# A change to a kernel

A Trainium2 kernel in raw Bass. Each change is traced through the code before it is run; then its result is given, and at the end why.

## The inputs

From the reference program:

~~~python
D_MODEL = 1024
BATCH = 1
SEQ = 1024
DEPTH = 2
MIX_WIDTH = D_MODEL
RWKV_WIDTH = MIX_WIDTH // 2
RWKV_HEAD = 64
RWKV_HEADS = RWKV_WIDTH // RWKV_HEAD
W_LORA = 64
A_LORA = 64
G_LORA = 128
LRU_WIDTH = MIX_WIDTH - RWKV_WIDTH
LRU_BLOCKS = 8
LRU_BLOCK = LRU_WIDTH // LRU_BLOCKS
LRU_CONV = 4
LRU_C = 8.0
S5_WIDTH = MIX_WIDTH
S5_GROUP = 16
S5_GROUPS = S5_WIDTH // S5_GROUP
S5_STATE = 64
D_FF = 2816
FFN_CONV = 3
NORM_EPS = 1e-6
GN_EPS = 64e-5
N_EVEN = (DEPTH + 1) // 2
N_ODD = DEPTH // 2
RWKV_SHIFT_COLS = 3 * RWKV_WIDTH + W_LORA + A_LORA + G_LORA
EVEN_IN_COLS = RWKV_SHIFT_COLS + 2 * LRU_WIDTH
kernel_name = "hybrid_rwkv7_rglru_s5_convffn"
~~~

The reference program's inputs, by name, type and shape:

~~~text
x: float32 [1, 1024, 1024]
e_norm_g: float32 [1, 1024]
e_w_in: float32 [1, 1024, 2816]
e_mu: float32 [1, 1792]
e_w0: float32 [1, 512]
e_w2: float32 [1, 64, 512]
e_a0: float32 [1, 512]
e_a2: float32 [1, 64, 512]
e_g2: float32 [1, 128, 512]
e_k_k: float32 [1, 512]
e_k_a: float32 [1, 512]
e_r_k: float32 [1, 8, 64]
e_ln_w: float32 [1, 512]
e_ln_b: float32 [1, 512]
e_conv_w: float32 [1, 4, 512]
e_conv_b: float32 [1, 512]
e_gate_a_w: float32 [1, 8, 64, 64]
e_gate_a_b: float32 [1, 512]
e_gate_x_w: float32 [1, 8, 64, 64]
e_gate_x_b: float32 [1, 512]
e_lru_lambda: float32 [1, 512]
e_w_out: float32 [1, 1024, 1024]
o_norm_g: float32 [1, 1024]
o_w_in: float32 [1, 1024, 1024]
o_A_re: float32 [1, 64, 64]
o_A_im: float32 [1, 64, 64]
o_log_dt: float32 [1, 64]
o_B_re: float32 [1, 64, 64, 16]
o_B_im: float32 [1, 64, 64, 16]
o_C_re: float32 [1, 64, 16, 64]
o_C_im: float32 [1, 64, 16, 64]
o_D: float32 [1, 1024]
o_w_glu: float32 [1, 1024, 2048]
f_norm_g: float32 [2, 1024]
f_w_up: float32 [2, 1024, 5632]
f_conv_w: float32 [2, 3, 5632]
f_conv_b: float32 [2, 5632]
f_w_down: float32 [2, 2816, 1024]
final_norm_g: float32 [1024]
~~~

## The kernel

This version passes the check below. Parts that the changes do not touch are left out, as marked.

~~~python
import math
from contextlib import ExitStack
import concourse.bass as bass
from concourse import mybir
F32 = mybir.dt.float32
F32R = mybir.dt.float32r
ALU = mybir.AluOpType
ACT = mybir.ActivationFunctionType
P = 128
D_MODEL = 1024
SEQ = 1024
HALF = 512
DT = D_MODEL // P
RW = 512
RT = RW // P
# ... lines 16 to 24 left out
CH = 128
# ... lines 26 to 45 left out
def trunk(nc, io, out):
# ... lines 47 to 52 left out
    def sb(scope, name, shape, dt=F32):
        return scope.enter_context(nc.sbuf_tensor(name, shape, dt))
# ... lines 55 to 63 left out
        def wait(self):
            self.eng.wait_ge(self.sem, self.loop + self.n)
# ... lines 66 to 83 left out
        def wait(self, eng, name, i, k=1, back=0):
            eng.wait_ge(sem(f"{self.tag}_{name}"), i * self.per[name] + ((2 - back) * self.per[name] + k))
        def up(self, ins, name):
            ins.then_inc(sem(f"{self.tag}_{name}"), 1)
# ... lines 88 to 108 left out
    class Dense:
# ... lines 110 to 125 left out
        def take_hi(self, act, kt, pair, par, first=0, end=None, held=0):
            pair, par = ((pair + (first + par) // 2), (first + par) % 2) if first else (pair, par)
            for k, n in self.chunks(kt)[first:end]:
                act.wait_ge(w_loaded[par], pair * 16 + 16)
                act.wait_ge(w_used, pair * 2 + (par + 1) - held)
                nc.scalar.copy(self.hi[:, par, 0:n, :], self.raw[:, par, 0:n, :]).then_inc(w_hi_done, 1)
                pair, par = (pair + 1, 0) if par else (pair, 1)
        def take_lo(self, pool, kt, pair, par, first=0, end=None):
            pair, par = ((pair + (first + par) // 2), (first + par) % 2) if first else (pair, par)
            for k, n in self.chunks(kt)[first:end]:
                pool.wait_ge(w_hi_done, pair * 2 + (par + 1))
                pool.tensor_tensor(self.lo[:, par, 0:n, :], self.raw[:, par, 0:n, :],
                                   self.hi[:, par, 0:n, :].bitcast(F32), op=ALU.subtract).then_inc(w_lo_done, 1)
# ... lines 139 to 165 left out
    EV = 22
# ... lines 167 to 169 left out
    P_EVEN_AT = nc.sbuf_base - 4 * EV * SEQ
# ... lines 171 to 173 left out
    TOP_AT = P_EVEN_AT + 4 * 43968
    unscale = nc.alloc_sbuf_tensor_at("unscale", [P, 1], F32, offset=TOP_AT - 32)
    head_ones = nc.alloc_sbuf_tensor_at("head_ones", [P, P], F32, offset=TOP_AT)
    centre = nc.alloc_sbuf_tensor_at("centre", [P, P], F32, offset=TOP_AT + 4 * P)
    mid = nc.alloc_sbuf_tensor_at("mid", [P, RT], F32, offset=TOP_AT - 64)
    mid_scale = nc.alloc_sbuf_tensor_at("mid_scale", [P, 2, RT], F32, offset=TOP_AT - 96)
    end_scale = nc.alloc_sbuf_tensor_at("end_scale", [P, 2, RT], F32, offset=TOP_AT - 128)
    ones, lora_x, sig_g = (nc.alloc_sbuf_tensor_at(n, [P, CH], F32, offset=TOP_AT - 128 - 4 * CH * (k + 1))
                           for k, n in enumerate(("r_ones", "lora_x", "sig_g")))
    w_in = io["e_w_in"].rearrange("a (k p) n -> (a p) k n", p=P)
    names = ("decay", "logsum", "grow", "a", "kk", "ksq", "k2", "rk")
    flat_temps = p_even[:, 18:22, :].rearrange("p c t -> p (c t)")
    T = {n: flat_temps[:, HALF * k:HALF * (k + 1)].rearrange("p (i t) -> p i t", i=RT)
         for k, n in enumerate(names)}
    y_sq = T["ksq"]
    y_last, norm_last = T["grow"], T["a"]
    B_TOK, K_TOK, V_TOK = 0, 1, 2
    EYE = 6 * RT + 1
    SUM_SCALE = 65536.0
    R7 = Rounds("r", {
        "act": {"lora_in": 3, "sigmoid": 2, "ksq": 1, "roots": 2, "g_kept": 1, "exps": 4, "turned_kept": 3,
                "x0": 7, "xt0": 6, "akv": 2, "sa": 2, "y": 1, "y_sq": 2},
        "pe": {"lora": 3, "k_sum": 1, "bonus_sum": 1, "turned": 3, "a_ps": 8, "mx_ps0": 6, "mx_ps1": 6,
               "x_ps0": 13, "x_ps1": 13, "res_ps0": 2, "res_ps1": 2, "akv_ps": 1, "sa_ps": 2, "s_ps": 1,
               "y_ps": 1, "yc_ps": 1, "y_sum": 1},
        "dve": {"biased": 2, "logsum": 4, "mids": 1, "k2": 2, "k_floor": 1, "y_floor": 1, "kk": 1, "zr": 2,
                "ends": 1, "bonus": 1, "a_kept": 8, "first": 4, "mx0": 6, "mx1": 6, "x1": 7, "xt1": 6, "res0": 1, "res1": 1,
                "x_t0": 1, "x_t1": 1, "state_mid": 1, "state": 2, "gn": 1},
        "pool": {"v_now": 1, "a_zb": 2, "a_less": 2, "kk_raw": 1, "centred": 2, "rk": 2, "bk": 3, "first_t": 2, "out": 4},
    })
    last_chunk = NCH - 1
    start, wait, up = R7.start, R7.wait, R7.up
    def per_channel(name):
        return prm[:, COL[name]:COL[name] + RT].unsqueeze(2).to_broadcast([P, RT, CH])
    def over_tokens(ap, n=CH):
        return ap.unsqueeze(2).to_broadcast([P, RT, n])
    def tokens(first, n, c):
        return p_even[:, first:first + n, bass.ds(c * CH, CH)]
    def tt(out_, a, b, op):
# ... lines 213 to 220 left out
    def lora_codes_pe(pe, c):
        pe.wait_ge(lora_loaded, 96 if c else 48)
        wait(pe, "lora_in", c, 2)
        wait(pe, "turned_kept", c, 3, back=1)
        for i in range(RT):
            for k in range(2):
                rows = slice(k * HEAD, (k + 1) * HEAD)
                last = nc.tensor.matmul(prep_ps[k][:, i * CH:(i + 1) * CH], lora_w[rows, i * P:(i + 1) * P],
                                        lora_x[rows, :], start=True, stop=True)
                if i == RT - 1:
                    up(last, "lora")
    def lora_gate_pe(pe, c):
        wait(pe, "lora_in", c, 3)
        wait(pe, "biased", c, 1)
        up(product4(prep_ps[0], lambda i: lora_g[:, i * P:(i + 1) * P], lambda i: sig_g[:, :]), "lora")
    def head_sums(bank, sq):
        return nc.tensor.matmul(bank[:, :], head_ones[:, :], sq, start=True, stop=True)
    def k_sum_pe(pe, c):
        wait(pe, "ksq", c)
        wait(pe, "biased", c, 2)
        up(head_sums(prep_ps[1], T["ksq"]), "k_sum")
    def bonus_pe(pe, c):
        wait(pe, "rk", c, 2)
        wait(pe, "g_kept", c)
        up(nc.tensor.matmul(prep_ps[0][:, :], head_ones[:, :], T["rk"], start=True, stop=True), "bonus_sum")
    def centre_pe(pe, c):
        wait(pe, "y", c)
        if isinstance(c, int) and c == last_chunk - 1:
            wait(pe, "turned_kept", c + 1, 2)
        else:
            wait(pe, "k_floor", c + 2)
        up(nc.tensor.matmul(prep_ps[1][:, :], centre[:, :], y_c[:, :, :], start=True, stop=True), "yc_ps")
    def y_sum_pe(pe, c):
        wait(pe, "y_sq", c, 2)
        up(head_sums(prep_ps[1], y_sq[:, :, :]), "y_sum")
    def turn_pe(pe, c, s, n):
        src = (b_t[:, s, :, :], k_t[:, s, :, :], v_now[:, :, :])[n]
        if n == B_TOK:
            if c:
                wait(pe, "bonus", c)
            wait(pe, "bk", c, 3 if c else 2)
        if n == K_TOK:
            wait(pe, "kk", c)
            wait(pe, "bk", c, 1 if c else 3)
        if n == V_TOK:
            wait(pe, "turned_kept", c, 1)
            wait(pe, "v_now", c)
        bank = prep_ps[n % 2]
# ... lines 269 to 271 left out
    def scores_pe(pe, c, s, n):
        src = b_t if n < 2 else k_t
        if n == 0:
            wait(pe, "zr", c, 2)
            wait(pe, "bk", c, 3 if c else 2)
# ... lines 277 to 308 left out
    def grow_pe(pe, c, k):
        for g in range(2):
            wait(pe, f"x{g}", c, k)
            if k == 1:
                wait(pe, "a_zb", c, g + 1)
                wait(pe, "a_kept", c, 4 if g == 0 else 6)
            for i in range(RT):
                last = beside_zeros(banks[g][0], i, a_zb[g][:, i, :], X_AT[g] + i, start=i == 0, stop=i == RT - 1)
# ... lines 317 to 321 left out
    def close_pe(pe, c, k):
        for g in range(2):
            wait(pe, f"mx{g}", c, k)
            if k == 1:
                wait(pe, "first_t", c, g + 1)
# ... lines 327 to 331 left out
    def refine_pe(pe, c, s):
        for g in range(2):
            wait(pe, f"x{g}", c, LEVELS)
            wait(pe, "a_less", c, g + 1)
# ... lines 336 to 392 left out
    def codes_act(act, c):
        wait(act, "lora", c, 3, back=1)
        up(nc.scalar.activation(lora_x[0:HEAD, :], p_even[0:HEAD, 12, bass.ds(c * CH, CH)], ACT.Tanh), "lora_in")
        up(nc.scalar.activation(lora_x[HEAD:P, :], p_even[HEAD:P, 12, bass.ds(c * CH, CH)], ACT.Copy), "lora_in")
        up(nc.scalar.activation(sig_g[:, :], p_even[:, 13, bass.ds(c * CH, CH)], ACT.Sigmoid), "lora_in")
    def sigmoids_act(act, c):
        wait(act, "biased", c, 1)
        up(nc.scalar.activation(T["decay"], T["decay"], ACT.Sigmoid), "sigmoid")
        wait(act, "biased", c, 2)
        up(nc.scalar.activation(T["a"], T["a"], ACT.Sigmoid), "sigmoid")
    def square_act(act, c):
        wait(act, "kk_raw", c)
# ... lines 405 to 407 left out
        up(nc.scalar.activation(T["ksq"], T["kk"], ACT.Square), "ksq")
    def gate_act(act, c):
        wait(act, "k2", c, 2)
        wait(act, "lora", c, 3)
        up(nc.scalar.activation(tokens(4, RT, c), psum4(prep_ps[0]), ACT.Copy), "g_kept")
    def exps_act(act, c, s, k):
        if k == 0:
            wait(act, "centred", c, 1)
            wait(act, "state_mid", c, back=2)
            up(nc.scalar.activation(mid_scale[:, s, :], mid[:, :], ACT.Exp, scale=-EXP_MINUS_HALF), "exps")
            up(nc.scalar.activation(T["grow"], T["logsum"], ACT.Exp, scale=EXP_MINUS_HALF), "exps")
        else:
            wait(act, "centred", c, 2)
            up(nc.scalar.activation(T["decay"], T["decay"], ACT.Exp, scale=-EXP_MINUS_HALF), "exps")
            up(nc.scalar.activation(T["logsum"], T["logsum"], ACT.Exp, scale=-EXP_MINUS_HALF), "exps")
    def logs_act(act, c, first=0, n=2):
# ... lines 424 to 428 left out
        up(nc.scalar.activation(tile_, tile_, ACT.Ln, scale=SUM_SCALE), "roots")
    def roots_act(act, c, first=0, n=2):
        tile_ = norms[:, first:first + n, :, :]
        wait(act, "roots", c, 1)
        up(nc.scalar.activation(tile_, tile_, ACT.Exp, scale=-0.5, bias=unscale[:, 0:1]), "roots")
    def centred_act(act, c, last=False):
# ... lines 435 to 438 left out
        up(nc.scalar.activation(y_c[:, :, :], psum4(prep_ps[1]), ACT.Copy), "y_sq")
        up(nc.scalar.activation(y_sq[:, :, :], psum4(prep_ps[1]), ACT.Square), "y_sq")
    def turn_act(act, c, n):
        wait(act, "turned", c, n + 1)
        wait(act, ("s_ps", "s_ps", "y_ps")[n], c, back=1)
        up(nc.scalar.copy(by_token[:, n, :], prep_ps[n % 2][:, :]), "turned_kept")
    def level_act(act, c, k):
        wait(act, "x_ps0", c, 2 * k if k else 1)
        up(nc.scalar.copy(x_inv[0][:, :, :], psum4(banks[0][1])), "x0")
        if k:
            wait(act, "x_ps0", c, 2 * k + 1)
            up(nc.scalar.copy(x_inv_t[0][:, :, :], psum4(banks[0][2])), "xt0")
    def tail_act(act, c):
        wait(act, "akv_ps", c)
        for g in range(2):
            up(nc.scalar.copy(by_half[:, g, :, :], akv_banks[g].rearrange("p (i v) -> p i v", i=RT)), "akv")
    def sa_act(act, c):
        for g in range(2):
            wait(act, "sa_ps", c, g + 1)
            up(nc.scalar.copy(by_half[:, g, :, :], sa_banks[g].rearrange("p (i v) -> p i v", i=RT)), "sa")
    def y_act(act, c):
        wait(act, "y_ps", c)
        wait(act, "out", c, 4, back=1)
        if c == last_chunk:
            wait(act, "bk", c, 3)
        up(nc.scalar.copy(y_last if c == last_chunk else y_c[:, :, :], psum4(m[1][:, HALF:SEQ])), "y")
    def biased_dve(dve, c):
        wait(dve, "lora", c, 2)
        wait(dve, "zr", c, 1, back=1)
        up(tt(T["decay"], psum4(prep_ps[0]), per_channel("e_w0"), ALU.add), "biased")
        wait(dve, "bk", c, 2, back=1)
        up(tt(T["a"], psum4(prep_ps[1]), per_channel("e_a0"), ALU.add), "biased")
    def logsum_dve(dve, c):
        wait(dve, "sigmoid", c, 1)
# ... lines 473 to 476 left out
        wait(dve, "exps", c, 1, back=1)
        up(nc.vector.tensor_copy(mid[:, :], T["logsum"][:, :, CH // 2 - 1]), "mids")
    def k2_dve(dve, c):
        wait(dve, "sigmoid", c, 2)
        wait(dve, "bk", c, 3, back=1)
        up(nc.vector.scalar_tensor_tensor(out=T["k2"], in0=T["a"], scalar=-1.0, in1=per_channel("e_k_a"),
                                          op0=ALU.add, op1=ALU.mult), "k2")
        wait(dve, "k2", c, 1)
        up(nc.vector.scalar_tensor_tensor(out=T["k2"], in0=T["k2"], scalar=1.0, in1=tokens(4, RT, c),
                                          op0=ALU.add, op1=ALU.mult), "k2")
    def floor_dve(dve, c):
        wait(dve, "k_sum", c)
        wait(dve, "kk", c, back=1)
        up(nc.vector.tensor_scalar(norms[:, 0, :, :], psum4(prep_ps[1]), 1e-24, None, ALU.max), "k_floor")
    def y_floor_dve(dve, c):
        wait(dve, "y_sum", c)
        wait(dve, "gn", c, back=1)
        up(nc.vector.tensor_scalar(norms[:, 1, :, :], psum4(prep_ps[1]), 1.0 / HEAD, GN_EPS,
                                   ALU.mult, ALU.add), "y_floor")
    def zr_dve(dve, c, s):
        wait(dve, "roots", c, 2)
        up(tt(T["kk"], T["kk"], norms[:, 0, :, :], ALU.mult), "kk")
        wait(dve, "kk", c)
        wait(dve, "exps", c, 4)
        wait(dve, "y_ps", c, back=2)
        up(nc.vector.scalar_tensor_tensor(out=zr[:, s, :, 0, :], in0=T["kk"], scalar=-1.0, in1=T["decay"],
                                          op0=ALU.mult, op1=ALU.mult), "zr")
    def r_dve(dve, c, s):
        wait(dve, "exps", c, 4)
# ... lines 506 to 509 left out
    def bonus_dve(dve, c):
        wait(dve, "bonus_sum", c)
        wait(dve, "v_now", c)
        up(tt(tokens(8, RT, c), psum4(prep_ps[0]), v_now[:, :, :], ALU.mult), "bonus")
    def gn_dve(dve, c):
        wait(dve, "roots", c + 2, 2)
        up(tt(y_c[:, :, :], y_c[:, :, :], norms[:, 1, :, :], ALU.mult), "gn")
    def scores_dve(dve, c):
        mask = causal[:, :, :].rearrange("p a t -> p (a t)").unsqueeze(1).to_broadcast([P, 2, 2 * CH])
        for n in range(4):
            wait(dve, "a_ps", c, 2 * n + 2)
            if n == 0:
                wait(dve, "y_ps", c, back=1)
                wait(dve, "a_zb", c, 2, back=1)
# ... lines 524 to 533 left out
    def mask_dve(dve, c, k):
        for g in range(2):
            wait(dve, f"mx_ps{g}", c, k)
            if k == 1:
                wait(dve, "first_t", c, g + 1)
# ... lines 539 to 548 left out
    def mid_state_dve(dve, c, s):
        wait(dve, "exps", c, 1)
# ... lines 551 to 557 left out
    def tail_dve(dve, c, s, more):
        res_dve(dve, c, 0)
        if more:
            r_dve(dve, c + 1, 1 - s)
        res_dve(dve, c, 1)
        if more:
# ... lines 564 to 573 left out
    def ptt(pool, o, a, b, op, name):
        up(pool.tensor_tensor(o, a, b, op=op), name)
    def v_pool(pool, c):
        wait(pool, "bonus", c, back=1)
        wait(pool, "turned", c, 3, back=1)
        up(pool.tensor_copy(v_now[:, :, :], tokens(8, RT, c)), "v_now")
    def raw_pool(pool, c):
        wait(pool, "zr", c, 1, back=1)
        wait(pool, "bk", c, 3, back=1)
        ptt(pool, T["kk"], tokens(4, RT, c), per_channel("e_k_k"), ALU.mult, "kk_raw")
    def centre_pool(pool, c):
        wait(pool, "mids", c)
        ptt(pool, T["logsum"], T["logsum"], over_tokens(mid[:, :]), ALU.subtract, "centred")
        wait(pool, "centred", c, 1)
        ptt(pool, T["decay"], T["logsum"], T["decay"], ALU.subtract, "centred")
    def rk_pool(pool, c):
        wait(pool, "k2", c, 2)
        wait(pool, "bonus_sum", c, back=1)
        if c == 0:
            wait(pool, "kk", c)
        ptt(pool, T["rk"], tokens(0, RT, c), T["k2"], ALU.mult, "rk")
        wait(pool, "rk", c, 1)
        ptt(pool, T["rk"], T["rk"], per_channel("e_r_k"), ALU.mult, "rk")
    def k_pool(pool, c, s):
        wait(pool, "exps", c, 2)
        wait(pool, "a_ps", c, 8, back=2)
        wait(pool, "turned", c, 2, back=2)
        ptt(pool, k_t[:, s, :, :], T["k2"], T["grow"], ALU.mult, "bk")
    def b_pool(pool, c, s):
        wait(pool, "kk", c)
        wait(pool, "zr", c, 1)
        ptt(pool, T["kk"], T["kk"], T["a"], ALU.mult, "bk")
        wait(pool, "bk", c, 2)
        ptt(pool, b_t[:, s, :, :], T["kk"], T["grow"], ALU.mult, "bk")
    def a_zb_pool(pool, c):
        for g in range(2):
            wait(pool, "a_kept", c, 3 + g)
            wait(pool, f"mx_ps{g}", c, LEVELS - 1, back=1)
            ptt(pool, a_zb[g][:, :, :], a_b[g][:, :, 0, :],
                ident[:, :].unsqueeze(1).to_broadcast([P, RT, CH]), ALU.add, "a_zb")
    def a_less_pool(pool, c):
        for g in range(2):
            ptt(pool, a_b[g][:, :, 0, :], a_b[g][:, :, 0, :],
                ident[:, :].unsqueeze(1).to_broadcast([P, RT, CH]), ALU.subtract, "a_less")
    def first_pool(pool, c):
        for g in range(2):
            wait(pool, "first", c, 3 + g)
            wait(pool, f"x_t{g}", c, back=1)
            ptt(pool, x_inv_t[g][:, :, :], mx[g][:, :, :].bitcast(F32),
                ident[:, :].unsqueeze(1).to_broadcast([P, RT, CH]), ALU.add, "first_t")
    def out_pool(pool, c):
        wait(pool, "gn", c)
        ptt(pool, y_c[:, :, :], y_c[:, :, :], per_channel("e_ln_w"), ALU.mult, "out")
        wait(pool, "out", c, 1)
        ptt(pool, y_c[:, :, :], y_c[:, :, :], per_channel("e_ln_b"), ALU.add, "out")
        wait(pool, "out", c, 2)
        ptt(pool, y_c[:, :, :], y_c[:, :, :], tokens(8, RT, c), ALU.add, "out")
        wait(pool, "out", c, 3)
        ptt(pool, tokens(0, RT, c), y_c[:, :, :], tokens(4, RT, c), ALU.mult, "out")
    def turn_of_pe(pe, c, s, more, late):
# ... lines 634 to 637 left out
        if more:
# ... lines 639 to 641 left out
        for k in range(1, LEVELS):
            grow_pe(pe, c, k)
            if more and k == 1:
# ... lines 645 to 650 left out
            if more and k == 6:
# ... lines 652 to 655 left out
        if more:
# ... lines 657 to 659 left out
        if more:
            scores_pe(pe, c + 1, 1 - s, 0)
        tail_pe(pe, c)
    def turn_of_act(act, c, s, more, late):
        turn_act(act, c, K_TOK)
        turn_act(act, c, V_TOK)
        if more:
            codes_act(act, c + 1)
            square_act(act, c + 1)
        for k in range(LEVELS):
            level_act(act, c, k)
            if more and k == 0:
                sigmoids_act(act, c + 1)
            if late and k == 2:
                centred_act(act, c - 1, not more)
            if more and k == 2:
                gate_act(act, c + 1)
            if k in (3, 4):
                half = logs_act if k == 3 else roots_act
                if more:
                    half(act, c + 1, 0, 2 if late else 1)
                else:
                    half(act, c + 1, 1, 1)
            if more and k == 4:
                exps_act(act, c + 1, 1 - s, 0)
            if more and k == 5:
                exps_act(act, c + 1, 1 - s, 1)
        tail_act(act, c)
        sa_act(act, c)
        if more:
            turn_act(act, c + 1, B_TOK)
        y_act(act, c)
    def turn_of_dve(dve, c, s, more, late):
# ... lines 693 to 696 left out
        if more:
            biased_dve(dve, c + 1)
        for k in range(1, LEVELS):
            mask_dve(dve, c, k)
            if more and k == 1:
                floor_dve(dve, c + 1)
                logsum_dve(dve, c + 1)
            if more and k == 2:
# ... lines 705 to 711 left out
            if more and k == 6:
                zr_dve(dve, c + 1, 1 - s)
            close_dve(dve, c, k)
        tail_dve(dve, c, s, more)
    def turn_of_pool(pool, c, s, more, late):
        if more:
            raw_pool(pool, c + 1)
        a_zb_pool(pool, c)
        first_pool(pool, c)
        if more:
            v_pool(pool, c + 1)
        a_less_pool(pool, c)
        if more:
            centre_pool(pool, c + 1)
            rk_pool(pool, c + 1)
            k_pool(pool, c + 1, 1 - s)
            b_pool(pool, c + 1, 1 - s)
        if late:
            out_pool(pool, c - 1)
    def all_turns(eng, turn_of):
        for c in range(NCH):
            turn_of(eng, c, c % 2, c < last_chunk, c > 0)
    first_w = flat_temps[:, HALF * 7:HALF * 8]
    lora_w, lora_g = first_w, flat_temps[:, HALF * 2:HALF * 3]
    norms = first_w.rearrange("p (k i t) -> p k i t", k=1, i=RT)
# ... lines 737 to 741 left out
    def first_zr_dve(dve):
        wait(dve, "roots", 0, 2)
        up(tt(T["kk"], T["kk"], norms[:, 0, :, :], ALU.mult), "kk")
        wait(dve, "exps", 0, 4)
# ... lines 746 to 751 left out
    def first_keys_pool(pool):
        ptt(pool, T["a"], T["kk"], T["a"], ALU.mult, "bk")
        wait(pool, "bk", 0, 1)
        pool.tensor_tensor(T["a"], T["a"], T["grow"], op=ALU.mult)
        pool.tensor_tensor(T["k2"], T["k2"], T["grow"], op=ALU.mult)
    def first_bonus_act(act):
        wait(act, "bonus_sum", 0)
        nc.scalar.copy(T["ksq"], psum4(prep_ps[0]))
# ... lines 760 to 762 left out
    def first_rows_pool(pool):
        up(pool.tensor_copy(b_t[:, 0, :, :], T["a"]), "bk")
        up(pool.tensor_copy(k_t[:, 0, :, :], T["k2"]), "bk")
        pool.wait_ge(unit_free, 2 + EV)
        v_pool(pool, 0)
    def first_values_dve(dve):
        wait(dve, "v_now", 0)
        up(tt(tokens(8, RT, 0), T["ksq"], v_now[:, :, :], ALU.mult), "bonus")
    with ExitStack() as sc:
# ... lines 772 to 774 left out
        prep_ps = [g_psum[0][:, HALF * k:HALF * (k + 1)] for k in range(2)]
        dn = Dense(sc, "e")
# ... lines 777 to 781 left out
        held_hi, held_lo = (nc.alloc_sbuf_tensor_at(f"held_{n}", [P, 2, KC, P], F32R, offset=P_EVEN_AT + 4 * SEQ * k)
                            for k, n in enumerate(("hi", "lo")))
# ... lines 784 to 824 left out
        with nc.Block() as block:
            @block.sync
            def _(sp):
# ... lines 828 to 858 left out
                for g, name in enumerate(("e_gate_a_w", "e_gate_x_w")):
# ... lines 860 to 878 left out
            def _(pool):
# ... lines 880 to 886 left out
                for b in range(TB):
                    for h in range(2):
                        pool.wait_ge(x_hi, 2 * b + h + 1)
                        at = (slice(None), slice(KC * h, KC * h + KC), slice(b * P, (b + 1) * P))
                        pool.tensor_tensor(xn_lo[at], xn[:, b, KC * h:KC * h + KC, :], xn_hi[at].bitcast(F32),
                                           op=ALU.subtract).then_inc(x_lo, 1)
                    if b in (2, 3):
                        dn.take_lo(pool, DT, 0, 0, b - 2, b - 1)
                    if b in (4, 5):
                        s = b - 4
                        pool.wait_ge(w_hi_done, 3 + s)
                        pool.tensor_tensor(held_lo[:, s, :, :], held_raw[:, s, :, :],
                                           held_hi[:, s, :, :].bitcast(F32), op=ALU.subtract).then_inc(w_lo_done, 1)
# ... lines 900 to 1008 left out
            def _(act):
# ... lines 1010 to 1041 left out
                def xn_hi_act(b):
                    for h in range(2):
                        act.wait_ge(x_scaled, 3 * b + h + 2)
                        nc.scalar.copy(xn_hi[:, KC * h:KC * h + KC, b * P:(b + 1) * P],
# ... lines 1046 to 1054 left out
                for b in range(TB):
# ... lines 1056 to 1058 left out
                    nc.scalar.copy(x_res[:, KC:DT, b * P:(b + 1) * P],
# ... lines 1060 to 1063 left out
                    nc.scalar.copy(x_root_wide[:, b % 2, :], spread_ps(b)).then_inc(x_kept, 1)
                    if b:
                        xn_hi_act(b - 1)
                    if b == 3:
                        dn.take_hi(act, DT, 0, 0)
                    if b in (4, 5):
                        act.wait_ge(w_loaded[b - 4], 32)
                        nc.scalar.copy(held_hi[:, b - 4, :, :], held_raw[:, b - 4, :, :]).then_inc(w_hi_done, 1)
                xn_hi_act(TB - 1)
                act.wait_ge(x_turned, 2 * TB + 2)
                nc.scalar.copy(prm[:, :].rearrange("p (k c) -> p k c", c=P), turned_prm).then_inc(x_hi, 1)
                act.wait_ge(tables, 8)
                nc.scalar.activation(lam_abs[:, :], lam_abs[:, :], ACT.Exp, scale=-1.0).then_inc(lam_exp, 1)
                for n in range(1, EV):
                    if n > 1:
                        dn.take_hi(act, DT, n, 0, 0, 1, 2 if n == 2 else 0)
# ... lines 1080 to 1089 left out
                    if n > 1:
                        dn.take_hi(act, DT, n, 0, 1, 2, 2 if n == 2 else 0)
# ... lines 1092 to 1122 left out
            def _(dve):
# ... lines 1124 to 1188 left out
                def masks_dve():
                    dve.wait_ge(sem("masks_pool"), 1 + 2 * LEVELS + 3)
                    link = Link(dve, "masks_dve")
                    link.run(nc.vector.tensor_copy(head_ones[:, :], same_block[:, 6, :]))
                    for k in range(LEVELS):
                        link.run(nc.vector.tensor_tensor(level_mask[:, k, :], same_block[:, k + 1, :], same_block[:, k, :],
                                                         ALU.subtract))
# ... lines 1196 to 1202 left out
                    nc.vector.scalar_tensor_tensor(out=centre[:, :], in0=head_ones[:, :], scalar=-1.0 / HEAD,
# ... lines 1204 to 1235 left out
                for n in range(EV):
# ... lines 1237 to 1246 left out
                    elif tile >= CONV0:
# ... lines 1248 to 1253 left out
                    elif n < EV - 1:
# ... lines 1255 to 1283 left out
    with ExitStack() as sc:
        lora_w = sb(sc, "lora_w", [P, RW])
        lora_g = sb(sc, "lora_g", [P, RW])
        v_now = sb(sc, "v_now", [P, RT, CH])
# ... lines 1288 to 1294 left out
        a_zb = [sb(sc, f"a_zb{g}", [P, RT, CH], F32R) for g in range(2)]
        rounded = sb(sc, "rounded", [P, 6 * RT + 3, CH], F32R)
        x_inv, x_inv_t, mx = ([rounded[:, 1 + (2 * k + g) * RT:1 + (2 * k + g + 1) * RT, :] for g in range(2)]
                              for k in range(3))
        eye = rounded[:, EYE, :]
        x_t = [sb(sc, f"x_t{g}", [P, RT, CH]) for g in range(2)]
        akv = sb(sc, "akv", [P, RW])
        sa = akv
        y_c = sb(sc, "y_c", [P, RT, CH])
        state = sb(sc, "state", [P, RT, HEAD])
        state_mid = sb(sc, "state_mid", [P, RT, HEAD])
        prep_ps = [ps(sc, f"prep_ps{k}", [P, HALF]) for k in range(2)]
        m = [ps(sc, f"main_ps{k}", [P, SEQ]) for k in range(3)]
        banks = [(m[0][:, 0:HALF], m[0][:, HALF:SEQ], m[1][:, 0:HALF]),
                 (m[1][:, HALF:SEQ], m[2][:, 0:HALF], m[2][:, HALF:SEQ])]
        score_banks = ((m[0][:, 0:HALF], m[0][:, HALF:SEQ]), (m[1][:, 0:HALF], m[2][:, HALF:SEQ]),
                       (m[2][:, 0:HALF], m[1][:, HALF:SEQ]), (m[1][:, 0:HALF], m[2][:, HALF:SEQ]))
        eyes4 = eye.unsqueeze(1).to_broadcast([P, RT, CH])
        akv_banks = (m[2][:, 0:RT * HEAD], m[0][:, HALF:HALF + RT * HEAD])
        sa_banks = (m[1][:, 0:RT * HEAD], m[2][:, HALF:HALF + RT * HEAD])
        state_bank, y_bank = m[2][:, 0:HALF], m[1][:, HALF:SEQ]
        by_half = akv[:, :].rearrange("p (i g v) -> p g i v", g=2, v=HEAD)
        w_out = io["e_w_out"].rearrange("a (k p) n -> (a p) k n", p=P)
        dense_raw = nc.alloc_sbuf_tensor_at("dense_raw", [P, 2, KC, P], F32, offset=P_EVEN_AT + 38 * 4 * SEQ)
# ... lines 1319 to 1371 left out
    def at(name, shape, where, dt=F32):
        return nc.alloc_sbuf_tensor_at(name, shape, dt, offset=where)
    TILE = 4 * SEQ
    A_AT = P_EVEN_AT
# ... lines 1376 to 1379 left out
    a_hi, a_lo = (at(f"a_{n}", [P, DT, SEQ], A_AT + 8 * k * TILE, F32R) for k, n in enumerate(("hi", "lo")))
    c_hi, c_lo = (at(f"c_{n}", [P, DT, SEQ], C_AT + 8 * k * TILE, F32R) for k, n in enumerate(("hi", "lo")))
    gate, val, spread, ssum = (at(n, [P, SEQ], B_AT + k * TILE) for k, n in enumerate(("gate", "val", "spread", "ssum")))
# ... lines 1383 to 1390 left out
    def unit_products(dn, pe, kt, x_hi, x_lo, unit, slot, chunk, wait_tile=None):
# ... lines 1392 to 1407 left out
    class LateNorm:
# ... lines 1409 to 1426 left out
        def tile_dve(self, dve, c):
            dve.wait_ge(n_hi, self.tiled * DT + c + 1)
            nc.vector.scalar_tensor_tensor(out=self.lo[:, c, :], in0=x_res[:, c, :], scalar=col(self.g_name, self.g_at + c),
                                           in1=self.hi[:, c, :].bitcast(F32), op0=ALU.mult,
                                           op1=ALU.subtract).then_inc(ln_lo, 1)
# ... lines 1432 to 1464 left out
        def keep_act(self, act):
            act.wait_ge(n_wide, self.n + 1)
            nc.scalar.copy(spread[:, :], self.wide[:, :]).then_inc(ln_kept, 1)
# ... lines 1468 to 1587 left out
    POS = {k: p for p, k in enumerate(ORDER)}
# ... lines 1589 to 1599 left out
    class Ffn:
# ... lines 1601 to 1610 left out
        def __init__(self, layer, dn, down_acc, nm, after, groups, banks, early_at, late_at, raw_at, h_places, tables=None,
# ... lines 1612 to 1640 left out
            self.raw = {n: raws[:, k, :, :] for k, n in enumerate(("11", "12", "21", "22"))}
# ... lines 1642 to 1645 left out
            self.c_hi = [here(f"h_hi{k}", [P, SEQ], hi, F32R) for k, (hi, lo) in enumerate(places)]
            self.c_f32 = [here(f"h_f32_{k}", [P, SEQ], lo) for k, (hi, lo) in enumerate(places)]
            self.c_lo = [here(f"h_lo{k}", [P, SEQ], lo, F32R) for k, (hi, lo) in enumerate(places)]
# ... lines 1649 to 1685 left out
        def sum_blocks(self, dve, j, t):
# ... lines 1687 to 1699 left out
            nc.vector.tensor_tensor(self.f32(j, t), self.f32(*a), self.f32(*b), ALU.subtract).then_inc(x_sum, 1)
        def cast_act(self, act, j, b):
# ... lines 1702 to 1711 left out
            nc.scalar.copy(self.x_hi(j, b), self.f32(j, b)).then_inc(x_cast, 1)
        def rest_dve(self, dve, j, b):
            if b in ("low", "high", "top"):
                self.after_cast(dve, j, "high" if b == "top" else b)
                nc.vector.tensor_tensor(self.some(self.early, self.late, j, b, 1),
                                        self.some(self.early32, self.late32, j, b, 1),
                                        self.some(self.early, self.late, j, b, 0).bitcast(F32), ALU.subtract).then_inc(x_rest, 1)
# ... lines 1719 to 1722 left out
            nc.vector.tensor_tensor(self.x_lo(j, b), self.f32(j, b), self.x_hi(j, b).bitcast(F32),
                                    ALU.subtract).then_inc(x_rest, 1)
# ... lines 1725 to 1739 left out
        def w_hi_act(self, act, n):
# ... lines 1741 to 1749 left out
            nc.scalar.copy(self.ring_hi[n % 4], self.source(k)).then_inc(q_hi, 1)
        def w_lo_pool(self, pool, n):
            pool.wait_ge(q_hi, self.q_used0 + n + 1)
            pool.tensor_tensor(self.ring_lo[n % 4], self.source(ORDER[n % SEVEN]), self.ring_hi[n % 4].bitcast(F32),
                               op=ALU.subtract).then_inc(q_lo, 1)
        def first_sums_pool(self, pool, i):
# ... lines 1756 to 1760 left out
            pool.tensor_tensor(self.s2, self.s1, self.raw["11"], op=ALU.subtract).then_inc(q_sum, 1)
        def third_sum_pool(self, pool, i):
            pool.tensor_tensor(self.raw["21"], self.raw["11"], self.raw["21"], op=ALU.subtract).then_inc(q_sum, 1)
        def fourth_sum_pool(self, pool, i):
            self.wait_raw(pool, i, "12")
            pool.tensor_tensor(self.s2, self.raw["12"], self.s2, op=ALU.subtract).then_inc(q_sum, 1)
# ... lines 1767 to 1971 left out
        def chunk_lo(self, pool, g, j):
            pair, k, n = self.pair_chunks(g)[j]
            for s in range(2):
                hi, lo = self.down_place(g, j, s)
                pool.wait_ge(w_hi_done, pair * 2 + (s + 1))
                pool.tensor_tensor(lo[:, 0:n, :], self.dn.raw[:, s, 0:n, :], hi[:, 0:n, :].bitcast(F32),
                                   op=ALU.subtract).then_inc(w_lo_done, 1)
# ... lines 1979 to 1993 left out
        def snap_act(self, act, i, name):
# ... lines 1995 to 2003 left out
            nc.scalar.copy(self.kept_at(i, name), self.quarters(i)[place]).then_inc(q_snap, 1)
# ... lines 2005 to 2016 left out
        def h_hi_act(self, act, m):
            act.wait_ge(h_in[m % 4], self.in0[m % 4] + 16 * (m // 4 + 1))
            place = self.h_at[m]
            nc.scalar.copy(self.c_hi[place][:, :], self.c_f32[place][:, :]).then_inc(f_hi, 1)
        def h_lo_dve(self, dve, m):
            dve.wait_ge(f_hi, self.made + m + 1)
            place = self.h_at[m]
            nc.vector.tensor_tensor(self.c_lo[place][:, :], self.c_f32[place][:, :], self.c_hi[place][:, :].bitcast(F32),
                                    ALU.subtract).then_inc(f_lo, 1)
        def chunk_hi(self, act, g, j):
            pair, k, n = self.pair_chunks(g)[j]
            for s in range(2):
# ... lines 2029 to 2033 left out
                nc.scalar.copy(hi[:, 0:n, :], self.dn.raw[:, s, 0:n, :]).then_inc(w_hi_done, 1)
# ... lines 2035 to 2370 left out
    class Tables:
# ... lines 2372 to 2623 left out
        def turns_pool(self, pool, i, part):
# ... lines 2625 to 2639 left out
            else:
                pool.tensor_tensor(tmp[1], cos, far_sin, op=ALU.mult).then_inc(t_turned, 1)
                pool.wait_ge(t_turned, 6 * i + 4)
                pool.tensor_tensor(turn[0], turn[0], tmp[0], op=ALU.subtract).then_inc(t_turned, 1)
# ... lines 2644 to 2655 left out
        def states_dve(self, dve, n):
# ... lines 2657 to 2660 left out
            for g in range(2):
                half = slice(g * 64, (g + 1) * 64)
                for part in range(2):
                    nc.vector.tensor_tensor(t_hx[half, :, part, :, g * 16:(g + 1) * 16].rearrange("p q k c -> p k q c"),
                                            t_mh[half, 2 * part, :, :, :], t_mh[half, 2 * part + 1, :, :, :],
                                            ALU.subtract).then_inc(t_dve, 1)
# ... lines 2667 to 2700 left out
        def half_act(self, act, n):
            if n:
                act.wait_ge(t_filters_out, 32 * n)
            for q in range(2):
                act.wait_ge(t_pe, 4 * n + q + 1)
                nc.scalar.copy(t_in[:, q, :], self.turned[q][:, :]).then_inc(t_kept, 1)
# ... lines 2707 to 2712 left out
            nc.scalar.copy(t_fir[:, :, 1, :], self.k1[:, :, :]).then_inc(t_kept, 1)
# ... lines 2714 to 2742 left out
    with ExitStack() as sc:
        dn = Stream(sc, "o")
# ... lines 2745 to 2752 left out
        u_out = Dense.u
# ... lines 2754 to 2788 left out
        def hi_place(act, n):
            act.wait_ge(w_loaded[n % 2], 16 * (u_glu + n // 2) + 16)
            act.wait_ge(w_used, 2 * u_glu + n + 1)
            nc.scalar.copy(dn.hi[:, n % 2, :, :], dn.raw[:, n % 2, :, :]).then_inc(w_hi_done, 1)
        def lo_place(pool, n):
            pool.wait_ge(w_hi_done, 2 * u_glu + n + 1)
            pool.tensor_tensor(dn.lo[:, n % 2, :, :], dn.raw[:, n % 2, :, :], dn.hi[:, n % 2, :, :].bitcast(F32),
                               op=ALU.subtract).then_inc(w_lo_done, 1)
# ... lines 2797 to 2812 left out
        def y_part(dve, k):
# ... lines 2814 to 2818 left out
            nc.vector.tensor_tensor(c_lo[:, k, :], p_even[:, y_tiles[k], :], c_hi[:, k, :].bitcast(F32),
                                    ALU.subtract).then_inc(y_lo_dve, 1)
        def y_hi_act(act, k):
            nc.scalar.copy(c_hi[:, k, :], p_even[:, y_tiles[k], :]).then_inc(y_hi_done, 1)
# ... lines 2823 to 2826 left out
        def last_sum_pe(pe):
            wait(pe, "y_sq", last_chunk, 2)
            up(nc.tensor.matmul(y_sum_ps, head_ones[:, :], y_sq, start=True, stop=True), "y_sum")
# ... lines 2830 to 2833 left out
        def last_roots_act(act):
            wait(act, "y_floor", last_chunk)
            up(nc.scalar.activation(norm_last, norm_last, ACT.Ln, scale=SUM_SCALE), "roots")
            wait(act, "roots", last_chunk + 2, 1)
            up(nc.scalar.activation(norm_last, norm_last, ACT.Exp, scale=-0.5, bias=unscale[:, 0:1]), "roots")
# ... lines 2839 to 2841 left out
        def last_out_dve(dve):
            wait(dve, "roots", last_chunk + 2, 2)
# ... lines 2844 to 2862 left out
        def out_products(pe, n, first, end):
            unit, chunk = OUT_PLACES[n]
            if not chunk and first == 0:
                pe.wait_ge(unit_free, u_out + unit + 1)
            pe.wait_ge(w_lo_done, 2 * u_out + n + 3)
# ... lines 2868 to 2873 left out
        def g_part(eng, k, done):
            eng.wait_ge(y_hi_done, Y_ACT + k + 1)
            eng.tensor_tensor(a_lo[:, k, :], y_s5[:, k, :], a_hi[:, k, :].bitcast(F32), op=ALU.subtract).then_inc(done, 1)
# ... lines 2877 to 2886 left out
        with nc.Block() as block:
            @block.sync
            def _(sp):
                for n in range(2, len(OUT_PLACES)):
                    load_out(sp, dn.raw, n, OUT_PLACES[n][1], OUT_PLACES[n][0])
                for k, name in enumerate(("o_A_re", "o_A_im")):
# ... lines 2893 to 2930 left out
                for i in range(DT - 1):
# ... lines 2932 to 2936 left out
                    elif i:
# ... lines 2938 to 2963 left out
            def _(pool):
                pool.sem_inc(f_h, 1)
                pool.sem_inc(f_lo, 1)
                dn.take_lo(pool, DT, u_out, 0)
                dn.take_lo(pool, DT, u_out + 1, 0)
                with pool.Fori(1, DT // 2 - 1) as i:
                    for s in range(2):
                        dn.take_lo(pool, DT, i * 2 + (u_out + s), 0)
# ... lines 2972 to 2975 left out
                for n in range(DT):
                    for chunk in range(2):
# ... lines 2978 to 2980 left out
                        elif n > 2:
# ... lines 2982 to 2995 left out
            def _(pe):
# ... lines 2997 to 3005 left out
                with pe.Fori(1, DT // 2 - 1) as i:
                    for s in range(2):
                        for chunk in range(2):
                            unit_products(dn, pe, DT, c_hi, c_lo, i * 2 + (u_out + s), s, chunk, y_ready)
# ... lines 3010 to 3089 left out
            def _(act):
                dn.take_hi(act, DT, u_out, 0, 0, 1)
                y_hi_act(act, 1)
                last_centred_act(act)
                dn.take_hi(act, DT, u_out, 0, 1, 2)
                last_roots_act(act)
                dn.take_hi(act, DT, u_out + 1, 0, 0, 1)
                wait(act, "out", last_chunk, RT + 2)
                for k in range(4, DT):
                    y_hi_act(act, k)
                dn.take_hi(act, DT, u_out + 1, 0, 1, 2)
                for c in range(DT - 2):
                    if c in (2, 4):
                        dn.take_hi(act, DT, u_out + c + 1, 0, 0, 1)
                        ffn0.cast_act(act, c // 2 - 1, "low")
                        dn.take_hi(act, DT, u_out + c + 1, 0, 1, 2)
                        ffn0.cast_act(act, c // 2 - 1, "high")
                    elif c:
                        dn.take_hi(act, DT, u_out + c + 1, 0)
                    act.wait_ge(unit_free, u_out + c + 3)
                    ffn0.block_act(act, c)
                ffn0.before_out_act(act, out_end + 1, (unit_free, u_out + DT - 2 + 3))
                ffn0.out_blocks_act(act, out_end + 1, (unit_free, u_out + DT - 1 + 3))
                ffn0.work_act(act, lambda act: dn.take_hi(act, DT, u_in, 0))
                def gelu_act(i):
                    act.wait_ge(s5_pe, outputs_done(i))
                    if i:
                        act.wait_ge(y_moved, 256 * i)
                    nc.scalar.activation(y_gelu[:, :, :, :], y_ps[:, :, :, :], ACT.Gelu_apprx_tanh).then_inc(s5_gelu, 1)
                    if i > DT - 3:
                        move_y(act, i, (0, 1))
                def keep_u(n):
# ... lines 3122 to 3125 left out
                    for q in range(4):
                        for r in range(4):
                            last = nc.scalar.copy(u_now[32 * r:32 * r + 32, n % 2, q, :, :], acc[32 * q:32 * q + 32, :, :, 3 - r])
                    last.then_inc(unit_free, 1)
                def keep_hi(k):
                    act.wait_ge(y_moved, 256 * (k + 1))
                    nc.scalar.copy(a_hi[:, k, :], y_s5[:, k, :]).then_inc(y_hi_done, 1)
                dn.take_hi(act, DT, u_in + 1, 0, 0, 1)
                nm1.root_act(act)
                dn.take_hi(act, DT, u_in + 1, 0, 1, 2)
                nm1.keep_act(act)
                dn.take_hi(act, DT, u_in + 2, 0, 0, 1)
                keep_u(0)
                dn.take_hi(act, DT, u_in + 2, 0, 1, 2)
                keep_u(1)
                for i in range(DT - 2):
                    if i < DT - 3:
                        dn.take_hi(act, DT, u_in + i + 3, 0)
# ... lines 3144 to 3163 left out
                for i in range(DT):
                    if i == DT - 1:
                        ffn1.before_last_act(act, glu_end + 1)
                    elif i == 1:
                        dn.take_hi(act, DT, u_glu + 3, 0, 1, 2)
                        dn.wait_unit(act, u_glu + 2, 1)
                    elif i in (2, 4):
                        dn.take_hi(act, DT, u_glu + 2 * i + 1, 0, 0, 1)
                        ffn1.cast_act(act, i // 2 - 1, "low")
                        dn.take_hi(act, DT, u_glu + 2 * i + 1, 0, 1, 2)
                        ffn1.cast_act(act, i // 2 - 1, "high")
                        dn.wait_unit(act, u_glu + 2 * i, 1)
                    elif i:
                        dn.take_hi(act, DT, u_glu + 2 * i + 1, 0)
# ... lines 3178 to 3185 left out
                    if i:
                        dn.take_hi(act, DT, u_glu + 2 * i + 2, 0)
                    else:
                        dn.take_hi(act, DT, u_glu + 3, 0, 0, 1)
# ... lines 3190 to 3193 left out
            def _(dve):
# ... lines 3195 to 3206 left out
                for c in range(DT - 2):
                    residual_add_dve(dve, dn, c, c % 2, *((u_out + c, 1) if c else (u_out + 1, 0)))
# ... lines 3209 to 3239 left out
                def scan_rest_dve(i):
# ... lines 3241 to 3245 left out
                    up(nc.vector.tensor_tensor(y, y, yt, ALU.subtract))
# ... lines 3247 to 3260 left out
                    up(nc.vector.tensor_tensor(px, px, xt[:, :, past], ALU.subtract))
# ... lines 3262 to 3315 left out
~~~

## The check

Each version is built for the chip and then run in the instruction-level simulator with its race detector on. The run must end, and the outputs must be finite and agree with the reference within bounds. A version can fail by a data race, a semaphore race, a deadlock, NaN or inf, wrong values, a read of memory that it has not written, or a refusal by the build. The simulator fills memory that was never written with NaN and refuses most reads of bytes that still belong to an earlier tile.

## Change 1, to the kernel above

~~~diff
--- before.py
+++ after.py
@@ -191,7 +191,7 @@
     EYE = 6 * RT + 1
     SUM_SCALE = 65536.0
     R7 = Rounds("r", {
-        "act": {"lora_in": 3, "sigmoid": 2, "ksq": 1, "roots": 2, "g_kept": 1, "exps": 4, "turned_kept": 3,
+        "act": {"rk_hi": 1, "lora_in": 3, "sigmoid": 2, "ksq": 1, "roots": 2, "g_kept": 1, "exps": 4, "turned_kept": 3,
                 "x0": 7, "xt0": 6, "akv": 2, "sa": 2, "y": 1, "y_sq": 2},
         "pe": {"lora": 3, "k_sum": 1, "bonus_sum": 1, "turned": 3, "a_ps": 8, "mx_ps0": 6, "mx_ps1": 6,
                "x_ps0": 13, "x_ps1": 13, "res_ps0": 2, "res_ps1": 2, "akv_ps": 1, "sa_ps": 2, "s_ps": 1,
@@ -199,7 +199,7 @@
         "dve": {"biased": 2, "logsum": 4, "mids": 1, "k2": 2, "k_floor": 1, "y_floor": 1, "kk": 1, "zr": 2,
                 "ends": 1, "bonus": 1, "a_kept": 8, "first": 4, "mx0": 6, "mx1": 6, "x1": 7, "xt1": 6, "res0": 1, "res1": 1,
                 "x_t0": 1, "x_t1": 1, "state_mid": 1, "state": 2, "gn": 1},
-        "pool": {"v_now": 1, "a_zb": 2, "a_less": 2, "kk_raw": 1, "centred": 2, "rk": 2, "bk": 3, "first_t": 2, "out": 4},
+        "pool": {"rk_lo": 1, "v_now": 1, "a_zb": 2, "a_less": 2, "kk_raw": 1, "centred": 2, "rk": 2, "bk": 3, "first_t": 2, "out": 4},
     })
     last_chunk = NCH - 1
     start, wait, up = R7.start, R7.wait, R7.up
@@ -233,6 +233,8 @@
         wait(pe, "lora_in", c, 3)
         wait(pe, "biased", c, 1)
         up(product4(prep_ps[0], lambda i: lora_g[:, i * P:(i + 1) * P], lambda i: sig_g[:, :]), "lora")
+    ones_r = nc.alloc_sbuf_tensor_at("ones_r", [P, P], F32R, offset=TOP_AT)
+    rk_lo = nc.alloc_sbuf_tensor_at("rk_lo", [P, RT, CH], F32R, offset=P_EVEN_AT + 4 * (18 * SEQ + 7 * HALF))
     def head_sums(bank, sq):
         return nc.tensor.matmul(bank[:, :], head_ones[:, :], sq, start=True, stop=True)
     def k_sum_pe(pe, c):
@@ -242,7 +244,20 @@
     def bonus_pe(pe, c):
         wait(pe, "rk", c, 2)
         wait(pe, "g_kept", c)
-        up(nc.tensor.matmul(prep_ps[0][:, :], head_ones[:, :], T["rk"], start=True, stop=True), "bonus_sum")
+        if isinstance(c, int) and c == 0:
+            last = nc.tensor.matmul(prep_ps[0][:, :], head_ones[:, :], T["rk"], start=True, stop=True)
+        else:
+            wait(pe, "rk_lo", c - 1)
+            for k, part in enumerate((rk_hi[:, :, :], rk_lo[:, :, :])):
+                last = nc.tensor.matmul(prep_ps[0][:, :], ones_r[:, :], part, start=k == 0, stop=k == 1)
+        up(last, "bonus_sum")
+    def rk_hi_act(act, c):
+        wait(act, "rk", c, 2)
+        wait(act, "bonus_sum", c, back=1)
+        up(nc.scalar.copy(rk_hi[:, :, :], T["rk"]), "rk_hi")
+    def rk_lo_pool(pool, c):
+        wait(pool, "rk_hi", c - 1)
+        ptt(pool, rk_lo[:, :, :], T["rk"], rk_hi[:, :, :].bitcast(F32), ALU.subtract, "rk_lo")
     def centre_pe(pe, c):
         wait(pe, "y", c)
         if isinstance(c, int) and c == last_chunk - 1:
@@ -674,6 +689,8 @@
                 centred_act(act, c - 1, not more)
             if more and k == 2:
                 gate_act(act, c + 1)
+            if more and k == 3:
+                rk_hi_act(act, c + 1)
             if k in (3, 4):
                 half = logs_act if k == 3 else roots_act
                 if more:
@@ -724,6 +741,7 @@
         if more:
             centre_pool(pool, c + 1)
             rk_pool(pool, c + 1)
+            rk_lo_pool(pool, c + 1)
             k_pool(pool, c + 1, 1 - s)
             b_pool(pool, c + 1, 1 - s)
         if late:
@@ -1303,6 +1321,7 @@
         y_c = sb(sc, "y_c", [P, RT, CH])
         state = sb(sc, "state", [P, RT, HEAD])
         state_mid = sb(sc, "state_mid", [P, RT, HEAD])
+        rk_hi = sb(sc, "rk_hi", [P, RT, CH], F32R)
         prep_ps = [ps(sc, f"prep_ps{k}", [P, HALF]) for k in range(2)]
         m = [ps(sc, f"main_ps{k}", [P, SEQ]) for k in range(3)]
         banks = [(m[0][:, 0:HALF], m[0][:, HALF:SEQ], m[1][:, 0:HALF]),
~~~

### Trace

1. Hunks in order.
 - R7 tables: "rk_hi": 1 for act and "rk_lo": 1 for pool, so two new semaphores.
 - `ones_r`: F32R [P, P] at TOP_AT, the address of `head_ones`. `rk_lo`: F32R [P, RT, CH] at P_EVEN_AT + 4*(18*SEQ + 7*HALF).
 - `bonus_pe`: for c > 0, two F32R matmuls into `prep_ps[0]` after a wait on rk_lo.
 - New `rk_hi_act` and `rk_lo_pool`.
 - Act turn: `rk_hi_act(act, c + 1)` at k == 3. Pool turn: `rk_lo_pool(pool, c + 1)` between rk_pool and k_pool.
 - `rk_hi`: F32R, 2048 bytes per partition, last SBUF tensor of the mix scope.

2. Semaphore arithmetic. `wait` asks for `i * per + ((2 - back) * per + k)`, so chunk i, event k is reached at (i+2)*per + k, and with nothing of chunk 0 the count stands at 2*per. `start` is left out; the existing back=2 waits at chunk 0 agree with a start of 2*per.
 - Neither new event is raised for chunk 0: `rk_hi_act` and `rk_lo_pool` are called with c + 1, so the chunks are 1 to 7.
 - Chunk 1 raises rk_hi to 3. `wait(pool, "rk_hi", c - 1)` with c=1 asks 0+2+1 = 3. Chunk 4: raised to 6, asked 3+2+1 = 6. Chunk 7: raised to 9, asked 9.
 - rk_lo has the same numbers through `wait(pe, "rk_lo", c - 1)`. The odd-looking c - 1 is exactly the missing chunk 0, and no wait passes one chunk early.
 - Each semaphore has one incrementing engine.

3. Where does `rk_lo` lie? `flat_temps` is p_even rows 18 to 21, and T[n] takes HALF*k onward. "rk" is the eighth name, k=7, so `rk_lo` is byte for byte T["rk"]. `rk_lo_pool` therefore subtracts in place: output and in0 have the same addresses, element by element, with no shifted overlap.

4. Does anything else still need T["rk"] when it is overwritten?
 - Readers of the chunk's rk are `rk_hi_act` (ACT) and formerly PE. Pool waits on rk_hi, which is raised by the copy itself, so the ACT read is over.
 - PE for c > 0 now reads `rk_lo`, after its wait on pool's subtract.
 - The pool's own second rk product comes before: ACT waited `wait(act, "rk", c, 2)`, and pool waited on ACT, so the chain orders it even across the Q7 cores.
 - The next chunk's rk_pool writes these bytes after `wait(pool, "bonus_sum", c, back=1)`, and bonus_sum is on the last matmul; the Trainium skill's TensorE page states that MATMULs complete in program order, so one increment on the second covers both.

5. Reuse of `rk_hi`. Write for chunk c waits `bonus_sum` back=1: at c=1 this asks 0+2+1 = 3, raised by chunk 0's `bonus_pe`; at c=7 it asks 9, chunk 6's. So both PE reads of the earlier chunk are done. Pool's read of the earlier `rk_hi` precedes rk_lo, which PE waited on before bonus_sum. PE's read of the new `rk_hi` is ordered through rk_lo. No gap is left.

6. Chunk 0: `isinstance(c, int) and c == 0` keeps the old fp32 matmul on `head_ones` and T["rk"], in the prologue where `rk_hi` is not yet bound. Later calls come from `all_turns`, a Python loop, after `rk_hi` is bound as a local of trunk that the closures see. No name is read too soon.

7. Does the new chain close a cycle? ACT at k == 3 waits for rk of chunk c+1. On pool that needs raw, a_zb, first, v, a_less, centre, rk.
 - Centre needs mids, which `logsum_dve` raises at DVE k == 1. Rk needs k2 event 2. `gate_act` at ACT k == 2 already waits `wait(act, "k2", c, 2)`, so k2 cannot depend on ACT beyond k = 2 in the passing version.
 - `rk_pool` also needs bonus_sum of the earlier chunk, an earlier turn's event. v_pool needs bonus of chunk c and turned 3 of chunk c, both before level work.
 - a_zb, first and a_less need a_kept, first and old levels only.
 So rk arrives without ACT k ≥ 3.

8. The other direction: pool now stops at rk_lo until ACT k == 3. Behind it are k_pool, b_pool and out_pool(c - 1). k_pool needs exps 2, given at ACT k == 4, so pool was already bound to reach a later ACT point there. b_pool needs zr from DVE k == 6. Nothing that ACT level 3 needs comes from those: `level_act` waits on x_ps0 alone.

9. PE: `bonus_pe` now waits on ACT after level_act(3), which needs x_ps0 event 7. If it sat before level 3's product on PE, this would hang. Its place is among left-out lines: the bodies after `if more and k == 1:` and `if more and k == 6:`, or the block after the loop. It must come after g_kept (ACT k == 2) and before `turn_act(act, c + 1, B_TOK)`, through bonus on DVE. Lines 645 to 650 have to hold k_sum, the gate and the two y steps that logs at k == 3 need, which leaves k == 6 as the natural place. At k == 6 level 3 is long finished. The printed lines do not settle it, so a residual risk stays.

10. Operand rules.
 - ACT copy F32 to F32R, as in `take_hi`; pool tensor_tensor to F32R with a bitcast operand, as in `take_lo`. GpSimd touches only SBUF here. The matmuls have both operands F32R, 512 columns, one bank; `start=k == 0, stop=k == 1` is one group, and `prep_ps[0]` is free by the kept wait on g_kept.
 - `ones_r`: who writes its bytes? `link.run(nc.vector.tensor_copy(head_ones[:, :], ...))` in the earlier block, under the name `head_ones` and as F32. The bytes are written, so no NaN. Under the name `ones_r` there is no writer at all. Would the build want the producer of an F32R matmul operand to write F32R? The Trainium skill does not say; a rule that follows names finds no unrounded writer, one that follows addresses would object. It stays the second residual risk.

11. Values. `head_ones` comes from `same_block`, whose neighbouring levels are subtracted as masks, so its entries look like 0 and 1, exact in F32R. hi plus lo carries rk to about twice the rounded mantissa, the same split used for every dense weight. The bonus sum stays close to fp32.

12. Space: `rk_hi` adds 2 KiB at the end of the scope, so earlier addresses are unmoved. The stack must stay under the lora_x group at TOP_AT - 1664; lines 1288 to 1294 are left out, so the total cannot be formed. The later preload `dense_raw` ends at 39 tiles from P_EVEN_AT, and whether that lies below `rk_hi` depends on the same lines.

13. Weighing. The counts, the in-place alias, the `rk_hi` reuse and the visible engine order all close. What remains rests on unseen lines: the place of `bonus_pe`, space, and a builder rule on `ones_r`. The riskiest new access is pool's overwrite of T["rk"] as `rk_lo`, closed by `wait(pool, "rk_hi", c - 1)` before it and `wait(pool, "bonus_sum", c, back=1)` after. The forecast is that the version passes; a refusal over `ones_r` would be the first fault otherwise.

Verdict before the run: it passes the check (chance of passing: 69 in 100).

### Result

The version read memory that it had not written, or went out of bounds.

~~~text
RuntimeError: Attempt to read data for sbuf tensor ones_r_58 (id: 24) accessed memory that's potentially conflicting with
  - head_ones_50 (line 176, 
~~~

## Trying a fix

The message says that a read through `ones_r` met bytes held by `head_ones`, the tensor of line 176. Both handles are [P, P] at `TOP_AT`. The only printed write of those bytes is `link.run(nc.vector.tensor_copy(head_ones[:, :], same_block[:, 6, :]))`, under the name `head_ones`; nothing writes `ones_r`. Its first read is the first split matmul of `bonus_pe` for chunk 1. The added `ones_r` allocation set this off. Step 10 saw the missing writer but expected at most a refusal by the build. A repair has to give the constant one tensor that is written as F32R and read in both types. Making that one tensor F32R needs no new space or event. `rk_lo` also overlays another handle, `p_even`, but it is written under its own name before each read, so it stays.

~~~diff
--- before.py
+++ after.py
@@ -174,5 +174,6 @@
     TOP_AT = P_EVEN_AT + 4 * 43968
     unscale = nc.alloc_sbuf_tensor_at("unscale", [P, 1], F32, offset=TOP_AT - 32)
-    head_ones = nc.alloc_sbuf_tensor_at("head_ones", [P, P], F32, offset=TOP_AT)
+    ones_r = nc.alloc_sbuf_tensor_at("head_ones", [P, P], F32R, offset=TOP_AT)
+    head_ones = ones_r[:, :].bitcast(F32)
     centre = nc.alloc_sbuf_tensor_at("centre", [P, P], F32, offset=TOP_AT + 4 * P)
     mid = nc.alloc_sbuf_tensor_at("mid", [P, RT], F32, offset=TOP_AT - 64)
@@ -234,5 +235,4 @@
         wait(pe, "biased", c, 1)
         up(product4(prep_ps[0], lambda i: lora_g[:, i * P:(i + 1) * P], lambda i: sig_g[:, :]), "lora")
-    ones_r = nc.alloc_sbuf_tensor_at("ones_r", [P, P], F32R, offset=TOP_AT)
     rk_lo = nc.alloc_sbuf_tensor_at("rk_lo", [P, RT, CH], F32R, offset=P_EVEN_AT + 4 * (18 * SEQ + 7 * HALF))
     def head_sums(bank, sq):
@@ -1208,5 +1208,5 @@
                     dve.wait_ge(sem("masks_pool"), 1 + 2 * LEVELS + 3)
                     link = Link(dve, "masks_dve")
-                    link.run(nc.vector.tensor_copy(head_ones[:, :], same_block[:, 6, :]))
+                    link.run(nc.vector.tensor_copy(ones_r[:, :], same_block[:, 6, :]))
                     for k in range(LEVELS):
                         link.run(nc.vector.tensor_tensor(level_mask[:, k, :], same_block[:, k + 1, :], same_block[:, k, :],
~~~

The write, the F32R reads and the fp32 reads now belong to one tensor, and its entries, likely 0 and 1, survive the rounding. Left-out reads of `head_ones` keep their F32 type through the bitcast. No count and no byte total changes. New risks are a left-out use that needs a tensor rather than a view, and faults hidden so far: `rk_hi` overlapping the preload, or `rk_lo` over `p_even`. A pass is more likely than not. Chance of passing: 72 in 100.

The patched version passed the check.

The patched version passed the check; it was not run on a chip. It removes the read that the simulator refused: the constant has one tensor, now written as F32R, and both matmuls of the split stay, with no wait added. The same bytes are written and read in the same order as before the patch, so the patch likely only quiets the check. The try said that a repair "has to give the constant one tensor", which is too strong: an `ones_r` with bytes of its own and a write under its own name would also keep the rule. If the entries are 0 and 1, as the try supposes from partly left-out lines, the stored values do not change. The run also clears the `rk_lo` alias and the space, which the forecast left open. No other printed place needs mending.

## Why change 1 failed

The rule comes from the check and the message: bytes belong to the tensor they were written under, and most reads through another allocation are refused. Before the change, the printed lines both wrote and read these bytes as `head_ones[:, :]`, which kept them within it. `rk_lo`, also an alias, does not meet the rule, since Pool writes it under that name before PE reads it; the patched version keeps it and passes.

On a chip, likely only the checker objects: the SBUF page gives an operand as a start address and steps, and `head_ones` is filled in an earlier block. Exactness of those values read as F32R was not run.

The trace in hindsight. Step 10 reached the place and left it open. It wrote "Under the name `ones_r` there is no writer at all", then asked only whether the builder wants an F32R producer and called the answer a "residual risk". "The bytes are written, so no NaN" rules out NaN, but it does not answer whether a read under the other name is allowed. The check's own text says that the simulator "refuses most reads of bytes that still belong to an earlier tile", and the two `offset=TOP_AT` allocations, one written and the other read, meet that rule on every schedule.

Step 13 forecast a pass, which was false. It rightly named `ones_r` as the first fault otherwise, but as a builder rule, where the simulator refused a read, and it called the `T["rk"]` overwrite the riskiest access. The patched version keeps that overwrite and passes.

The rounds counts in step 2 and the alias address in step 3 recount correctly. The place of `bonus_pe` and the space, left open in steps 9 and 12, are unchanged in the patched version, which passes with them.

To carry over. When a change allocates a second tensor over an existing one's bytes, for another dtype or for any other reason, check that the bytes of each read were last written under the name that reads them; in this simulator, for most reads, bytes written under the other name do not count. A bitcast view of one tensor, as in the patch, is not a second name.
